# A change to a kernel

A Trainium2 kernel in raw Bass. Each change is traced through the code before it is run; then its result is given, and at the end why.

## The inputs

From the reference program:

~~~python
D_MODEL = 2048
BATCH = 1
SEQ = 256
DEPTH = 1
DEC_BATCH = 8
DEC_SEQ = 4
PAST_LEN = 2048
PAGE_SIZE = 128
D_MIX = D_MODEL
D_MLSTM = D_MIX // 2
N_HEADS = 4
HEAD_DIM = D_MLSTM // N_HEADS
D_CONV = D_MIX - D_MLSTM
CONV_WIDTH = 31
D_FF = 5632
CHUNK = 64
EPS = 1e-6
FFN_RES = 0.5
D_IN = 4 * D_MLSTM + 2 * D_CONV + 2 * N_HEADS
kernel_name = "hymba_mlstm_conformerconv_macaron_step"
_drawn_inputs = setup_inputs
def setup_inputs(seed: int = 0) -> dict:
    key = jax.random.key(seed)
    ks = iter(jax.random.split(key, 40))
    nrm = lambda shape, s: jax.random.normal(next(ks), shape, jnp.float32) * s
    gain = lambda shape: 1.0 + nrm(shape, 0.05)
    Lr = DEPTH
    b_f = jnp.broadcast_to(jnp.linspace(3.0, 6.0, N_HEADS, dtype=jnp.float32), (Lr, N_HEADS)) + nrm((Lr, N_HEADS), 0.01)
    return {
        "x_prompt": nrm((BATCH, SEQ, D_MODEL), 1.0),
        "x_sample": nrm((DEC_BATCH, DEC_SEQ, D_MODEL), 1.0),
        "state_mlstm_C": nrm((Lr, DEC_BATCH, N_HEADS, HEAD_DIM, HEAD_DIM), 0.1),
        "state_mlstm_n": nrm((Lr, DEC_BATCH, N_HEADS, HEAD_DIM), 0.1),
        "state_mlstm_m": nrm((Lr, DEC_BATCH, N_HEADS), 1.0),
        "state_conv": nrm((Lr, DEC_BATCH, CONV_WIDTH - 1, D_CONV), 0.5),
        "g_ffn1_pre": gain((Lr, D_MODEL)),
        "w_ffn1_gate": nrm((Lr, D_MODEL, D_FF), D_MODEL ** -0.5),
        "w_ffn1_up": nrm((Lr, D_MODEL, D_FF), D_MODEL ** -0.5),
        "w_ffn1_down": nrm((Lr, D_FF, D_MODEL), D_FF ** -0.5),
        "g_ffn1_post": gain((Lr, D_MODEL)),
        "g_mix_pre": gain((Lr, D_MODEL)),
        "w_in": nrm((Lr, D_MODEL, D_IN), D_MODEL ** -0.5),
        "b_igate": nrm((Lr, N_HEADS), 0.1),
        "b_fgate": b_f,
        "w_dw": nrm((Lr, CONV_WIDTH, D_CONV), CONV_WIDTH ** -0.5),
        "b_dw": nrm((Lr, D_CONV), 0.02),
        "g_conv_ln": gain((Lr, D_CONV)),
        "b_conv_ln": nrm((Lr, D_CONV), 0.02),
        "w_out": nrm((Lr, D_MIX, D_MODEL), D_MIX ** -0.5),
        "g_mix_post": gain((Lr, D_MODEL)),
        "g_ffn2_pre": gain((Lr, D_MODEL)),
        "w_ffn2_gate": nrm((Lr, D_MODEL, D_FF), D_MODEL ** -0.5),
        "w_ffn2_up": nrm((Lr, D_MODEL, D_FF), D_MODEL ** -0.5),
        "w_ffn2_down": nrm((Lr, D_FF, D_MODEL), D_FF ** -0.5),
        "g_ffn2_post": gain((Lr, D_MODEL)),
    }
def setup_inputs(seed=0):
    import zlib
    import numpy as np
    out = dict(_drawn_inputs(seed))
    spreads = {}
    factors = {'b_dw': 3.473, 'b_conv_ln': 7.614, 'g_ffn2_post': 3.455}
    for name, (base, spread) in spreads.items():
        noise = np.random.default_rng([zlib.crc32(name.encode()), seed]).standard_normal(out[name].shape)
        drawn = base * np.exp(spread * noise) if base else spread * noise
        out[name] = __import__('jax').numpy.asarray(drawn.astype(out[name].dtype))
    for name, factor in factors.items():
        out[name] = (out[name] * factor).astype(out[name].dtype)
    return out
~~~

## The kernel

This version passes the check below. Parts that the changes do not touch are left out, as marked.

~~~python
from contextlib import ExitStack
import concourse.bass as bass
import concourse.mybir as mybir
import numpy as np
F32 = mybir.dt.float32
F32R = mybir.dt.float32r
ALU = mybir.AluOpType
ACT = mybir.ActivationFunctionType
AX_X = mybir.AxisListType.X
P = 128
D_MODEL = 2048
D_FF = 5632
SEQ = 256
NB, NT = 8, 4
NS = NB * NT
TOK = SEQ + NS
H, DH = 4, 256
DC = DH // P
# ... lines 19 to 22 left out
EPS = 1e-6
XC = D_MODEL // P
CC = D_CONV // P
CH = 8
SLOTS = 4
PIECE = CH * P
FF_HALVES = (24, 20)
HEAD_TILES = 12
LOOK = 3
# ... lines 32 to 38 stand in the diff
FFN_PIECES = sum(UP_PIECES) + sum(DOWN_PIECES)
FFN_TILES = sum(2 * n + XC for n in FF_HALVES)
GATE_P, GATE_T = FFN_PIECES, FFN_TILES
HEAD_P, HEAD_T = GATE_P + XC // CH, GATE_T + 1
OUT_P, OUT_T = HEAD_P + H * HEAD_TILES * XC // CH, HEAD_T + H * HEAD_TILES
FFN2_P, FFN2_T = OUT_P + XC * XC // CH, OUT_T + XC
PIECES = FFN2_P + FFN_PIECES
# ... lines 46 to 51 left out
R_BM, R_EM, R_GK, R_WI, ROWS = 0, TOK, 2 * TOK, 3 * TOK, 3 * TOK + NS
# ... lines 53 to 61 left out
TAP_PAIRS = (4, 3, 3, 4)
TAPS_FROM = (13, 10, 10, 10)
LATE = (3, 0, 0, 3)
MIX_FROM = (FIRST - 1) * XC // CH
# ... lines 66 to 77 left out
TILE_KINDS = tile_kinds()
def tile_of(h, kind):
    return HEAD_T + TILE_KINDS.index((h, kind))
SPARE_BANK = {4: 5, 5: 6, GATE_T: 5, tile_of(0, "k0"): 6, FFN2_T + 4: 5, FFN2_T + 5: 6}
def tile_bank(T):
    return SPARE_BANK.get(T, T % 4)
# ... lines 84 to 89 stand in the diff
class Chain:
    def __init__(self, eng, sem):
        self.eng, self.sem, self.base, self.k, self.i, self.per = eng, sem, 0, 0, None, 0
    def link(self, ins):
        ins.then_inc(self.sem, 1)
        self.k += 1
        self.eng.wait_ge(self.sem, at(self.base + self.k, self.per, self.i))
    def enter(self, i, per):
        self.base, self.k, self.i, self.per = self.base + self.k, 0, i, per
    def leave(self, times):
        assert self.k == self.per, (self.k, self.per)
        self.base, self.k, self.i, self.per = self.base + self.per * times, 0, None, 0
def hybrid_layer_kernel(nc, stream, x_in, vecs, gate_vec, c_in, n_in, conv_in,
                        y_out, cp_out, np_out, cs_out, ns_out, m_out, conv_out):
    with ExitStack() as ctx:
        def sb(name, shape, dt=F32):
            return ctx.enter_context(nc.sbuf_tensor(name, shape, dt))
        def sem(name):
            return ctx.enter_context(nc.semaphore(name))
# ... lines 109 to 113 left out
        vec = sb("vec", [P, VEC])
        ones = sb("ones", [P, P])
        ident = sb("ident", [P, P])
        rstd = sb("rstd", [P, TOK])
# ... lines 118 to 123 stand in the diff
        pad_bytes = -(-4 * PADT // 32) * 32
        def place(name, shape, dt=F32, where=None):
            t = nc.alloc_sbuf_tensor_at(name, shape, dt, offset=where if where is not None else arena[0])
            if where is None:
# ... lines 128 to 151 left out
        rows = place("rows", [H, ROWS])
# ... lines 153 to 183 left out
        rowc = ssq[0:H, :]
        ysum = rpost
# ... lines 186 to 192 stand in the diff
        hi_ready = sem("hi_ready")
        lo_ready = [sem(f"lo_ready{s}") for s in range(SLOTS)]
        piece_done = sem("piece_done")
        tile_evicted = sem("tile_evicted")
# ... lines 197 to 204 stand in the diff
        pads_ready, az_ready, e_ready, e1_ready, ln_ready = (sem("pads_ready"), sem("az_ready"), sem("e_ready"),
                                                             sem("e1_ready"), sem("ln_ready"))
# ... lines 207 to 223 left out
        c_landed, out_stored, small_stored = sem("c_landed"), sem("out_stored"), sem("small_stored")
# ... lines 225 to 233 left out
        def gain(name, c):
            k = GAINS.index(name) * XC + c
            return vec[:, k:k + 1]
# ... lines 237 to 253 left out
        def _(sp):
            sp.dma_start(vec[:, :], vecs).then_inc(vec_landed, 16)
            for what, n in (("w", 0), ("x", 0), ("w", 1), ("x", 1), ("w", 2), ("w", 3), ("x", 2), ("x", 3)):
                if what == "w":
                    sp.dma_start(raw[:, n, :], stream[n]).then_inc(landed[n], 16)
                else:
                    sp.dma_start(x[:, 4 * n:4 * n + 4, :], x_in[:, 4 * n:4 * n + 4, :]).then_inc(x_landed[n], 16)
            with sp.Fori(1, PIECES // SLOTS) as m:
                for s in range(SLOTS):
                    sp.wait_ge(lo_ready[s], m * 1)
                    sp.dma_start(raw[:, s, :], stream[m * SLOTS + s]).then_inc(landed[s], 16)
# ... lines 265 to 275 stand in the diff
            sp.wait_ge(cp_stored, 16 * H)
            sp.wait_ge(small_stored, 32)
        @block.tensor
        def _(pe):
            def tile_start(T, per, i):
                if i is None and T in SPARE_BANK:
                    return
                if i is not None or T >= 4:
                    pe.wait_ge(tile_evicted, at(T - 7 if i is None and T - 4 in SPARE_BANK else T - 3, per, i))
# ... lines 285 to 304 left out
            def project_first(T, g, x_from):
                for t in range(FIRST):
                    tile_start(T + t, 0, None)
                for f in range(FIRST * XC):
# ... lines 309 to 314 left out
                    last = multiply(T + t, g + n, j, k, xh, xl, k == 0, k == XC - 1)
                    if j == CH - 1:
                        last.then_inc(piece_done, 1)
# ... lines 318 to 325 stand in the diff
                    if k == 0:
                        tile_start(T + t, tper, i)
# ... lines 328 to 330 left out
                    last = multiply(T + t, g + f // CH, f % CH, k, hh, hl, k == 0, k == n_chunks - 1)
                    if f % CH == CH - 1:
                        last.then_inc(piece_done, 1)
            def ffn(g, T, h_from, x_from, sums):
                for half, n in enumerate(FF_HALVES):
# ... lines 336 to 344 stand in the diff
                        start = 2
                    with pe.Fori(start, n // 2) as i:
                        for q in range(4):
                            project(T + q, g + 2 * q, 4, 8, i)
                    T, g = T + 2 * n, g + UP_PIECES[half]
                    tiles = 4 if half == 0 else 8
                    with pe.Fori(0, XC // tiles) as i:
                        down(T, g, 0, tiles, n, tiles, tiles * n // CH, i, h_from)
                    T, g, h_from = T + XC, g + DOWN_PIECES[half], h_from + n
                return g, T
# ... lines 355 to 365 stand in the diff
                    pe.wait_ge(args_ready, 1)
                    pe.wait_ge(rows_ready, 4)
                    pe.wait_ge(tile_evicted, tile_of(0, "k0") + 1)
# ... lines 369 to 373 left out
                pe.matmul(bank[5][:, 0:half], pick, rows[:, 0:half], start=True, stop=True).then_inc(rowsT_done, 1)
# ... lines 375 to 485 left out
            def between(p, j):
                for h in range(H):
# ... lines 488 to 500 left out
                        attend(h)
# ... lines 502 to 510 stand in the diff
                    ln_squares()
            for p in range(MIX_FROM, MIX):
# ... lines 513 to 516 left out
                for j in range(CH):
                    k = p % 2 * CH + j
                    last = multiply(T, g, j, k, xh, xl, k == 0, k == XC - 1)
# ... lines 520 to 555 left out
            for q in range(4):
                for n in range(DC):
                    last = multiply(OUT_T + q, OUT_P + 7, DC * q + n, early + n, mh, ml, False, n == DC - 1)
# ... lines 559 to 561 left out
            def out_half(T, g, lo, i):
                piece_start(g, 8, i)
                for j in range(CH):
                    if lo:
                        last = multiply_conv(T, g, j, j, j == CH - 1)
                    else:
                        last = multiply(T, g, j, j, mh, ml, j == 0, False)
                last.then_inc(piece_done, 1)
            with pe.Fori(1, XC // 4) as i:
                for q in range(4):
                    tile_start(OUT_T + q, 4, i)
# ... lines 573 to 585 stand in the diff
                if g >= PIECES:
                    return
                act.wait_ge(landed[g % SLOTS], at(16 * (g // SLOTS + 1), 16 * per // SLOTS, i))
# ... lines 589 to 598 stand in the diff
                        if splits[p] == c:
                            split_hi(g + p)
                    if n_new is None:
                        act.wait_ge(x_landed[c // 4], 16)
                    else:
                        act.wait_ge(x_new, n_new + c + 1)
                    act.activation(xh[:, c, :], x[:, c, :], ACT.Copy, scale=gain(pre, c)).then_inc(x_hi, 1)
                    if n_new is not None or c % 2:
                        act.activation(y[:, c, :], x[:, c, :], ACT.Square).then_inc(xsq_ready, 1)
            def ffn(g, T, f_from, sq_from, norm_at):
                for half, n in enumerate(FF_HALVES):
                    def gate_up(i, T, f, k, before, after):
                        for p in before:
                            split_hi(p, 8, i)
                        act.wait_ge(tile_evicted, at(T + 1, 4, i))
                        if i is not None or f >= 1:
                            act.wait_ge(gated, at(f, 2, i))
                        act.activation(scr[:, 2, :], scr[:, f % 2, :], ACT.Sigmoid).then_inc(sig_ready, 1)
                        for p in after:
                            split_hi(p, 8, i)
                        act.wait_ge(h_f32, at(f + 1, 2, i))
                        act.activation(hh[:, k, :], scr[:, 4, :], ACT.Copy).then_inc(h_hi, 1)
# ... lines 621 to 627 stand in the diff
                        gate_up(None, T + 6, f_from + 3, 3, (g + 17,), (g + 18,))
                    with act.Fori(2 - 2 * half, n // 2) as i:
                        for jj in range(2):
                            g4 = g + 4 * jj
                            gate_up(i, T + 2 * jj, f_from + jj, i * 2 + jj, (g4 + 3, g4 + 4), (g4 + 5, g4 + 6))
                    T, g = T + 2 * n, g + UP_PIECES[half]
# ... lines 634 to 662 stand in the diff
            def gate_logs():
                act.wait_ge(az_ready, 1)
                act.activation(gt[:, 3, :], gt[:, 2, :], ACT.Exp, scale=-1.0).then_inc(e_ready, 1)
# ... lines 666 to 765 left out
            def ln_part(p):
# ... lines 767 to 783 left out
                if p in (97, 98):
                    n = p - 97
                    act.wait_ge(piece_done, OUT_P)
                    act.wait_ge(ln_silu, 4 * (n + 1))
                    act.activation(xh[:, 4 * n:4 * n + 4, :], yc[:, 4 * n:4 * n + 4, :], ACT.Copy).then_inc(ln_hi, 1)
# ... lines 789 to 795 stand in the diff
                    gate_rows()
# ... lines 797 to 802 left out
                for h in range(H):
                    conv_part(h, p - CONV_AT[h])
                    head_part(h, p - KEYS_AT[h])
# ... lines 806 to 830 stand in the diff
            link = chain.link
            def split_lo(g, per=0, i=None):
                if g >= PIECES or not dve_splits(g):
                    return
# ... lines 835 to 850 stand in the diff
                                         in1=xh[:, c, :].bitcast(F32), op0=ALU.mult, op1=ALU.subtract)\
                   .then_inc(x_ready, 1)
            def x_operands(g, pre, n_x, splits):
                for c in range(XC):
                    for p in splits:
# ... lines 856 to 887 stand in the diff
                while n:
                    ins = dve.tensor_tensor(y[:, 0:n, :], y[:, 0:n, :], y[:, n:2 * n, :], ALU.add)
                    if n > 1:
                        link(ins)
                    else:
                        ins.then_inc(xsq_sum, 1)
                    n //= 2
            def evict_scaled(T, tper, i, out, k=None):
                src = bank[tile_bank(T)][:, 0:TOK]
                if k is None:
                    ins = dve.tensor_tensor(out, src, rstd[:, :], ALU.mult)
                else:
                    ins = dve.scalar_tensor_tensor(out=out, in0=src, scalar=k, in1=rstd[:, :], op0=ALU.mult,
# ... lines 901 to 903 left out
            def ffn(g, T, f_from, norm_at):
                for half, n in enumerate(FF_HALVES):
                    def gate_up(i, T, f, k, done, before, between):
                        for p in before:
                            split_lo(p, 8, i)
                        dve.wait_ge(piece_done, at(done[0], 8, i))
                        evict_scaled(T, 4, i, scr[:, f % 2, :])
                        for p in between:
                            split_lo(p, 8, i)
                        dve.wait_ge(piece_done, at(done[1], 8, i))
                        evict_scaled(T + 1, 4, i, scr[:, 3, :])
                        dve.wait_ge(gated, at(f + 1, 2, i))
                        dve.tensor_tensor(scr[:, 4, :], scr[:, 5 + f % 2, :], scr[:, 3, :], ALU.mult).then_inc(h_f32, 1)
                        dve.wait_ge(h_hi, at(f + 1, 2, i))
                        dve.tensor_tensor(hl[:, k, :], scr[:, 4, :], hh[:, k, :].bitcast(F32), ALU.subtract)\
# ... lines 919 to 926 stand in the diff
                        gate_up(None, T + 6, f_from + 3, 3, (g + 14, g + 16), (), (g + 18,))
                    with dve.Fori(2 - 2 * half, n // 2) as i:
                        for jj in range(2):
                            g4 = g + 4 * jj
                            gate_up(i, T + 2 * jj, f_from + jj, i * 2 + jj, (g4 + 2, g4 + 4), (g4 + 4,), (g4 + 6,))
                    T, g = T + 2 * n, g + UP_PIECES[half]
                    tiles = 4 if half == 0 else 8
                    per = tiles * n // CH
                    loops = XC // tiles
                    with dve.Fori(0, loops if g + per * loops < PIECES else loops - 1) as i:
                        down_body(g, T, tiles, n, per, i, half, 0)
                    if g + per * loops >= PIECES:
                        down_body(g + per * (loops - 1), T + tiles * (loops - 1), tiles, n, per, None, half,
                                  tiles * (loops - 1))
                    T, g, f_from = T + XC, g + DOWN_PIECES[half], f_from + n
            def down_body(g, T, tiles, n, per, i, half, d0):
                t = 0
                for p in range(per):
                    split_lo(g + p + LOOK, per, i)
                    if (p + 1) * CH >= (t + 1) * n:
                        dve.wait_ge(piece_done, at(g + p + 1, per, i))
                        out = y[:, at(d0 + t, tiles, i), :]
                        src = bank[(T + t) % 4][:, 0:TOK]
                        if half == 0:
                            ins = dve.tensor_copy(out, src)
                        else:
                            ins = dve.tensor_tensor(out, src, out, ALU.add)
                        ins.then_inc(tile_evicted, 1)
                        t += 1
            def evict(p):
# ... lines 957 to 965 left out
                elif kind[0] == "b":
                    if 2 * h + j:
                        dve.wait_ge(sigb_ready, 2 * h + j)
                    ins = dve.tensor_tensor(scr[:, 1, :], src, rstd[:, :], ALU.mult)
                elif kind[0] == "k":
                    ins = dve.scalar_tensor_tensor(out=qkvo[:, 1, j, :], in0=src, scalar=DH ** -0.5, in1=rstd[:, :],
                                                   op0=ALU.mult, op1=ALU.mult)
                elif kind[0] == "v":
                    ins = dve.tensor_tensor(qkvo[:, 2, j, :], src, rstd[:, :], ALU.mult)
                elif kind[0] == "q":
                    ins = dve.tensor_tensor(qkvo[:, 0, j, :], src, rstd[:, :], ALU.mult)
                else:
                    if 2 * h + j:
                        dve.wait_ge(osig_ready, 2 * h + j)
                    ins = dve.tensor_tensor(scr[:, 3, :], src, rstd[:, :], ALU.mult)
                ins.then_inc(tile_evicted, 1)
            dve.wait_ge(vec_landed, 16)
# ... lines 983 to 993 stand in the diff
            dve.tensor_tensor(g_in, gates[0:H, 0:TOK], rstd[0:H, :], ALU.mult)
            dve.tensor_tensor(g_f, gates[32:32 + H, 0:TOK], rstd[32:32 + H, :], ALU.mult).then_inc(tile_evicted, 1)
            dve.wait_ge(tile_evicted, GATE_T + 1)
# ... lines 997 to 1205 left out
            for t in range(4):
                if t < 3:
                    dve.wait_ge(out0_done, t + 1)
                else:
                    dve.wait_ge(piece_done, OUT_P + 8)
                out_evict(t, None)
            with dve.Fori(1, XC // 4) as i:
                for p in range(8):
                    split_lo(OUT_P + p + LOOK, 8, i)
# ... lines 1215 to 1228 stand in the diff
                if g >= PIECES or dve_splits(g):
                    return
                pool.wait_ge(hi_ready, at(g + 1, per, i))
                pool.tensor_tensor(wlo[:, g % SLOTS, :], raw[:, g % SLOTS, :], whi[:, g % SLOTS, :].bitcast(F32),
                                   ALU.subtract).then_inc(lo_ready[g % SLOTS], 1)
            def clear_ssq(k):
                if k:
# ... lines 1236 to 1258 stand in the diff
                        pool.wait_ge(sig_ready, at(f + 1, 2, i))
                        pool.tensor_tensor(scr[:, 5 + f % 2, :], scr[:, f % 2, :], scr[:, 2, :], ALU.mult)\
                            .then_inc(gated, 1)
                        split_lo(after, 8, i)
                    if half == 0:
                        gate_up(None, f_from, g + 11, g + 13)
                        gate_up(None, f_from + 1, g + 12, g + 14)
                        gate_up(None, f_from + 2, g + 15, g + 16)
                        gate_up(None, f_from + 3, g + 17, g + 18)
                    with pool.Fori(2 - 2 * half, n // 2) as i:
                        for jj in range(2):
                            gate_up(i, f_from + jj, g + 4 * jj + 3, g + 4 * jj + 5)
                    T, g = T + 2 * n, g + UP_PIECES[half]
                    tiles = 4 if half == 0 else 8
                    per = tiles * n // CH
# ... lines 1274 to 1291 stand in the diff
            pool.wait_ge(pool_chain, 1)
            pool.affine_select(out=ident[:, :], in_=ident[:, :], compare_op=ALU.not_equal, fill=1.0, base=0,
                               pattern=[[-1, P]], channel_multiplier=1).then_inc(consts_ready, 1)
            for c in range(XC):
                for p in START_SPLITS:
                    if START_SPLITS[p] == c:
                        split_lo(p)
                if c % 2 == 0:
                    pool.wait_ge(x_landed[c // 4], 16)
# ... lines 1301 to 1307 stand in the diff
            pool.memset(lfm[:, :], -3.0e38)
            pool.memset(igp[:, :], 0.0)
# ... lines 1310 to 1367 left out
            for p in range(MIX_FROM, MIX + 8):
                split_lo(HEAD_P + p + LOOK)
                if p == 9:
                    pool.wait_ge(norm_sum, 3)
                    pool.memset(wt[:, SEQ + P:SEQ + P + NS], 0.0).then_inc(wz_ready, 1)
# ... lines 1373 to 1379 left out
            pool.wait_ge(nn_ready, H)
# ... lines 1381 to 1399 stand in the diff
    out = chunks[flat[:, :, 1], :, flat[:, :, 0], :]
    return np.ascontiguousarray(out.transpose(0, 2, 1, 3)).reshape(len(flat), P, PIECE)
def _order(tiles, first):
    return [(t, k) for k in range(XC) for t in tiles[:first]] + [(t, k) for t in tiles[first:] for k in range(XC)]
def _ffn_pieces(gate, up, down):
# ... lines 1405 to 1407 left out
    for n in FF_HALVES:
        tiles = [t for f in range(f0, f0 + n) for t in (f, up_tile + f)]
# ... lines 1410 to 1423 left out
    per = D_MLSTM // P
    q0, k0, v0, o0, a0, b0 = (n * per for n in range(6))
    firsts = {"a": a0, "b": b0, "k": k0, "v": v0, "q": q0, "o": o0}
    tiles = [firsts[kind[0]] + DC * h + int(kind[1]) for h, kind in TILE_KINDS]
# ... lines 1428 to 1473 left out
~~~

## The check

Each version is built for the chip and then run in the instruction-level simulator with its race detector on. The run must end, and the outputs must be finite and agree with the reference within bounds. A version can fail by a data race, a semaphore race, a deadlock, NaN or inf, wrong values, a read of memory that it has not written, or a refusal by the build. The simulator fills memory that was never written with NaN and refuses most reads of bytes that still belong to an earlier tile.

## Change 1, to the kernel above

~~~diff
--- before.py
+++ after.py
@@ -32,7 +32,10 @@
 SQ_BUFS = 2
 START_SPLITS = {0: 0, 1: 1, 2: 3, 3: 5, 4: 8, 5: 10, 6: 12, 7: 14, 8: 15, 9: 15}
 NEXT_SPLITS = {4: 4, 5: 6, 6: 8, 7: 10, 8: 12, 9: 14}
-NEXT_LOW = {4: 6, 5: 9, 6: 10, 7: 13, 8: 14, 9: 16}
+NEXT_LOW = {4: 6, 5: 8, 6: 10, 7: 12, 8: 14, 9: 16}
+LAST_GROUPS = ((0, 4), (4, 8), (8, 10), (10, 12))
+LAST_POOL = ((12, 14), (14, 16))
+BLOCKS = (0, P, TOK - P)
 FIRST = 4
 UP_PIECES = [2 * n * XC // CH for n in FF_HALVES]
 DOWN_PIECES = [XC * n // CH for n in FF_HALVES]
@@ -84,6 +87,9 @@
 def dve_splits(g):
     if HEAD_P + MIX_FROM + LOOK <= g < HEAD_P + MIX + 8:
         return g - HEAD_P - LOOK in DVE_LO
+    for start in (GATE_P, FFN2_P):
+        if start + 4 <= g <= start + 9:
+            return True
     return g % 2 == 0
 def at(base, per, i):
     return base if i is None else i * per + base
@@ -118,6 +124,9 @@
         rpost = sb("rpost", [P, TOK])
         ssq = sb("ssq", [P, TOK])
         warm = sb("warm", [P, 8])
+        nvar = sb("nvar", [P, 4])
+        nsd = sb("nsd", [P, 4])
+        nfac = sb("nfac", [P, 4])
         sq = sb("sq", [P, 2, TOK])
         scr = sb("scr", [P, 7, TOK])
         arena = [-(-nc.sbuf_base // 32) * 32]
@@ -186,7 +195,8 @@
         qct = sq[:, :, :].rearrange("p a t -> p (a t)")[:, 0:2 * DH]
         hm = sq
         kv4 = cpr[:, :, :].rearrange("p c e -> p (c e)").rearrange("p (a c m) -> p a c m", a=2, c=DC)
-        bank = [ctx.enter_context(nc.psum_tensor(f"bank{i}", [P, 512], F32)) for i in range(8)]
+        psum = ctx.enter_context(nc.psum_tensor("bank", [P, 8, 512], F32))
+        bank = [psum[:, i, :] for i in range(8)]
         landed = [sem(f"piece_landed{s}") for s in range(SLOTS)]
         x_landed = [sem(f"x_landed{c}") for c in range(4)]
         vec_landed, small_landed = sem("vec_landed"), sem("small_landed")
@@ -197,8 +207,11 @@
         consts_ready = sem("consts_ready")
         x_hi, x_ready, x_new = sem("x_hi"), sem("x_ready"), sem("x_new")
         sq_ready, ssq_added, ssq_clear = sem("sq_ready"), sem("ssq_added"), sem("ssq_clear")
-        xsq_ready, xsq_sum, t_ready, rpost_ready = sem("xsq_ready"), sem("xsq_sum"), sem("t_ready"), sem("rpost_ready")
+        xsq_ready, xsq_sum, t_ready = sem("xsq_ready"), sem("xsq_sum"), sem("t_ready")
         norm_sum, norm_var, norm_sd = sem("norm_sum"), sem("norm_var"), sem("norm_sd")
+        norm_fac, norm_row, rstd_ready, rpost_ready = (sem("norm_fac"), sem("norm_row"), sem("rstd_ready"),
+                                                       sem("rpost_ready"))
+        y_scaled, y_new, y_pool, pool_t = sem("y_scaled"), sem("y_new"), sem("y_pool"), sem("pool_t")
         sig_ready, gated, h_f32, h_hi, h_ready = (sem("sig_ready"), sem("gated"), sem("h_f32"),
                                                   sem("h_hi"), sem("h_ready"))
         dve_chain, pool_chain = sem("dve_chain"), sem("pool_chain")
@@ -265,11 +278,14 @@
             for g in range(PIECES // SLOTS * SLOTS, PIECES):
                 sp.wait_ge(lo_ready[g % SLOTS], g // SLOTS)
                 sp.dma_start(raw[:, g % SLOTS, :], stream[g]).then_inc(landed[g % SLOTS], 16)
-            groups = ((0, 4), (4, 8), (8, 12), (12, 14), (14, 16))
-            for a, b in groups:
-                sp.wait_ge(x_new, 2 * XC + b)
+            for n, (a, b) in enumerate(LAST_GROUPS):
+                sp.wait_ge(y_new, n + 1)
                 sp.dma_start(y_out[:, a:b, :], x[:, a:b, :]).then_inc(out_stored, 16)
-            sp.wait_ge(out_stored, 16 * len(groups))
+                if 0 < n <= len(LAST_POOL):
+                    c, d = LAST_POOL[n - 1]
+                    sp.wait_ge(y_pool, n)
+                    sp.dma_start(y_out[:, c:d, :], x[:, c:d, :]).then_inc(out_stored, 16)
+            sp.wait_ge(out_stored, 16 * (len(LAST_GROUPS) + len(LAST_POOL)))
             sp.wait_ge(m_stored, 32)
             sp.wait_ge(conv_stored, 16 * H)
             sp.wait_ge(cs_stored, 16 * H)
@@ -318,8 +334,27 @@
             def keep_warm(n, out=bank[5]):
                 for _ in range(n):
                     pe.matmul(out[:, 0:P], ones[:, :], ones[:, :], start=True, stop=True)
-            def column_sums(out, src):
-                pe.matmul(out, ones[:, :], src, start=True, stop=True).then_inc(norm_sum, 1)
+            def token_sums(src, first, last):
+                for c, lo in enumerate(BLOCKS):
+                    mm = pe.matmul(bank[7][:, c:c + 1], src[:, lo:lo + P], ones[:, 0:1], start=first and c == 0,
+                                   stop=last, skip_group_check=True)
+                if last:
+                    mm.then_inc(norm_sum, 1)
+            def norm_row_to(k, banks):
+                pe.wait_ge(norm_fac, k + 1)
+                for b in banks:
+                    for c, (lo, n) in enumerate(((0, P), (P, P), (2 * P, NS))):
+                        mm = pe.matmul(bank[b][:, lo:lo + n], nfac[:, c:c + 1].broadcast_to([P, P]),
+                                       ident[:, P - n:P], start=True, stop=True)
+                    mm.then_inc(norm_row, 1)
+            def post_norm(stage, k, banks, idle):
+                pe.wait_ge(ssq_added, SQ_BUFS + (XC - 1) * (stage + 1))
+                token_sums(ssq, True, False)
+                keep_warm(idle)
+                pe.wait_ge(sq_ready, XC * (stage + 1))
+                token_sums(sq[:, 1, :], False, True)
+                keep_warm(idle)
+                norm_row_to(k, banks)
             def down(T, g, per_tile, tiles, n_chunks, tper, gper, i, h_from):
                 for f in range(tiles * n_chunks):
                     t, k = divmod(f, n_chunks)
@@ -336,9 +371,11 @@
                     start = 0
                     if half == 0:
                         def square_sum(k):
-                            if k == CH - 1:
+                            if k == 10:
                                 pe.wait_ge(xsq_sum, sums)
-                                column_sums(bank[4][:, 0:TOK], y[:, 0, :])
+                                token_sums(y[:, 0, :], True, True)
+                            if k == XC - 1:
+                                norm_row_to(2 * sums - 2, (4,))
                         project_first(T, g, x_from)
                         for q in range(FIRST, 2 * FIRST):
                             project(T + q, g + 2 * q, 0, 0, None, square_sum if q == FIRST else None)
@@ -355,11 +392,8 @@
             pe.wait_ge(consts_ready, 1)
             keep_warm(16)
             ffn(0, 0, 0, 0, 1)
+            post_norm(0, 1, (4,), 4)
             keep_warm(8)
-            pe.wait_ge(ssq_added, SQ_BUFS + XC)
-            column_sums(bank[4][:, 0:TOK], ssq[:, :])
-            keep_warm(20)
-            pe.wait_ge(norm_var, 2)
             project_first(GATE_T, GATE_P, XC)
             def broadcast_rows(h):
                 if h == 0:
@@ -502,9 +536,11 @@
                     b = updates.get((k - LATE[h], j))
                     if b is not None:
                         update_memory(h, b)
-                if (p, j) == (MIX_FROM, CH - 1):
+                if (p, j) == (MIX_FROM + 1, 2):
                     pe.wait_ge(xsq_sum, 2)
-                    column_sums(bank[4][:, 0:TOK], y[:, 0, :])
+                    token_sums(y[:, 0, :], True, True)
+                if (p, j) == (MIX_FROM + 1, CH - 1):
+                    norm_row_to(2, (4,))
                 if (p, j) == (88, 5):
                     ln_mean()
                 if (p, j) == (92, 2):
@@ -573,13 +609,10 @@
                     out_half(OUT_T + q, OUT_P + q, False, i)
                 for q in range(4):
                     out_half(OUT_T + q, OUT_P + 4 + q, True, i)
+            post_norm(1, 3, (4,), 4)
             keep_warm(8)
-            pe.wait_ge(ssq_added, SQ_BUFS + 2 * XC)
-            column_sums(bank[4][:, 0:TOK], ssq[:, :])
-            keep_warm(20)
             ffn(FFN2_P, FFN2_T, sum(FF_HALVES), 2 * XC, 3)
-            pe.wait_ge(ssq_added, SQ_BUFS + 3 * XC)
-            column_sums(bank[4][:, 0:TOK], ssq[:, :])
+            post_norm(2, 5, (4, 5), 4)
         @block.scalar
         def _(act):
             def split_hi(g, per=0, i=None):
@@ -589,10 +622,14 @@
                 if g >= SLOTS or i is not None:
                     act.wait_ge(piece_done, at(g - 3, per, i))
                 act.activation(whi[:, g % SLOTS, :], raw[:, g % SLOTS, :], ACT.Copy).then_inc(hi_ready, 1)
+            def sqrt_table(k):
+                act.activation(warm[:, k:k + 1], ones[:, 0:1], ACT.Sqrt)
             def norm_root(k, scale):
-                act.activation(warm[:, k:k + 1], ones[:, 0:1], ACT.Sqrt)
                 act.wait_ge(norm_var, k + 1)
-                act.activation(scr[:, 6, :], scr[:, 5, :], ACT.Sqrt, scale=scale).then_inc(norm_sd, 1)
+                act.activation(nsd[:, 0:3], nvar[:, 0:3], ACT.Sqrt, scale=scale).then_inc(norm_sd, 1)
+            def copy_rstd(k, rows):
+                act.wait_ge(norm_row, rows)
+                act.activation(rstd[:, :], bank[4][:, 0:TOK], ACT.Copy).then_inc(rstd_ready, 1)
             def x_operands(g, pre, n_new, splits):
                 for c in range(XC):
                     for p in splits:
@@ -621,7 +658,9 @@
                     if half == 0:
                         split_hi(g + 10)
                         split_hi(g + 11)
+                        sqrt_table(norm_at)
                         norm_root(norm_at, 1.0)
+                        copy_rstd(norm_at, norm_at + 1)
                         gate_up(None, T, f_from, 0, (g + 12,), (g + 13,))
                         gate_up(None, T + 2, f_from + 1, 1, (), (g + 14,))
                         gate_up(None, T + 4, f_from + 2, 2, (g + 15,), (g + 16,))
@@ -634,29 +673,35 @@
                     tiles = 4 if half == 0 else 8
                     per = tiles * n // CH
                     loops = XC // tiles
-                    last = g + per * loops == PIECES
-                    with act.Fori(0, loops - last) as i:
-                        down_body(g, T, tiles, n, per, i, half, sq_from, 0)
-                    if last:
-                        d = tiles * (loops - 1)
-                        down_body(g + per * (loops - 1), T + d, tiles, n, per, None, half, sq_from + d, d)
+                    if half == 0:
+                        with act.Fori(0, loops) as i:
+                            down_body(g, T, tiles, n, per, i, half, 0, 0, norm_at)
+                    else:
+                        for i in range(loops):
+                            d = tiles * i
+                            down_body(g + per * i, T + d, tiles, n, per, None, half, sq_from, d, norm_at + 1)
                     T, g, f_from = T + XC, g + DOWN_PIECES[half], f_from + n
-            def down_body(g, T, tiles, n, per, i, half, sq_from, d0):
+            def down_body(g, T, tiles, n, per, i, half, sq_from, d0, norm_at):
                 t = 0
                 for p in range(per):
                     split_hi(g + p + LOOK, per, i)
                     if (p + 1) * CH >= (t + 1) * n:
                         if half == 1:
-                            act.wait_ge(tile_evicted, at(T + t + 1, tiles, i))
-                            act.wait_ge(ssq_added, at(SQ_BUFS + sq_from + t - 1, tiles, i))
-                            act.activation(sq[:, (sq_from + t) % 2, :], y[:, at(d0 + t, tiles, i), :],
-                                           ACT.Square).then_inc(sq_ready, 1)
+                            c = d0 + t
+                            if c == XC - 1:
+                                sqrt_table(norm_at)
+                            act.wait_ge(tile_evicted, T + t + 1)
+                            act.wait_ge(ssq_added, SQ_BUFS + sq_from + c - 1)
+                            act.activation(sq[:, c % 2, :], y[:, c, :], ACT.Square).then_inc(sq_ready, 1)
+                            if norm_at == 5:
+                                act.activation(y[:, c, :], y[:, c, :], ACT.Copy, scale=gain("g_ffn2_post", c))\
+                                   .then_inc(y_scaled, 1)
                         t += 1
             act.wait_ge(vec_landed, 16)
             x_operands(0, "g_ffn1_pre", None, START_SPLITS)
             ffn(0, 0, 0, 0, 0)
+            norm_root(1, 4.0)
             split_hi(GATE_P + 3)
-            norm_root(1, 4.0)
             x_operands(GATE_P, "g_mix_pre", 0, NEXT_SPLITS)
             split_hi(GATE_P + 10)
             act.dma_start(upad[:, :, DEC_AT:UP_W], conv_in[0]).then_inc(hist_landed, 16)
@@ -789,7 +834,9 @@
             for p in range(MIX_FROM, MIX + 8):
                 split_hi(HEAD_P + p + LOOK)
                 if p == MIX_FROM:
+                    sqrt_table(2)
                     norm_root(2, 1.0)
+                    copy_rstd(2, 3)
                 if p == 9:
                     gate_logs()
                 if p == 12:
@@ -806,25 +853,32 @@
                     gate_part(h, p - GATE_O_AT[h])
             def out_squares(t, first, i):
                 act.wait_ge(tile_evicted, at(OUT_T + t + 1, 4, i))
-                n = XC + t
-                act.wait_ge(ssq_added, at(SQ_BUFS + n - 1, 4, i))
+                act.wait_ge(ssq_added, at(SQ_BUFS + XC - 1 + t - 1, 4, i))
                 if first:
                     act.wait_ge(mix_ready, 2 * H)
-                act.activation(sq[:, n % 2, :], y[:, at(t, 4, i), :], ACT.Square).then_inc(sq_ready, 1)
+                act.activation(sq[:, t % 2, :], y[:, at(t, 4, i), :], ACT.Square).then_inc(sq_ready, 1)
             for t in range(4):
                 out_squares(t, True, None)
-            with act.Fori(1, XC // 4) as i:
+            with act.Fori(1, XC // 4 - 1) as i:
                 for p in range(8):
                     split_hi(OUT_P + p + LOOK, 8, i)
                     if p >= 4:
                         out_squares(p - 4, False, i)
+            for p in range(8):
+                split_hi(OUT_P + p + LOOK, 8, XC // 4 - 1)
+                if p == 7:
+                    sqrt_table(3)
+                if p >= 4:
+                    out_squares(p - 4, False, XC // 4 - 1)
+            norm_root(3, 1.0)
             split_hi(FFN2_P + 3)
-            norm_root(3, 1.0)
             x_operands(FFN2_P, "g_ffn2_pre", XC, NEXT_SPLITS)
             act.wait_ge(cs_stored, 16 * H)
             act.wait_ge(cp_stored, 16 * H)
-            ffn(FFN2_P, FFN2_T, sum(FF_HALVES), 2 * XC, 4)
+            ffn(FFN2_P, FFN2_T, sum(FF_HALVES), 2 * (XC - 1), 4)
             norm_root(5, 4.0)
+            act.wait_ge(norm_row, 7)
+            act.activation(rpost[:, :], bank[5][:, 0:TOK], ACT.Copy).then_inc(rpost_ready, 1)
         @block.vector
         def _(dve):
             chain = Chain(dve, dve_chain)
@@ -835,16 +889,12 @@
                 dve.wait_ge(hi_ready, at(g + 1, per, i))
                 dve.tensor_tensor(wlo[:, g % SLOTS, :], raw[:, g % SLOTS, :], whi[:, g % SLOTS, :].bitcast(F32),
                                   ALU.subtract).then_inc(lo_ready[g % SLOTS], 1)
-            def norm_factor(k, out):
+            def norm_factor(k):
                 dve.wait_ge(norm_sum, k + 1)
-                dve.tensor_scalar(scr[:, 5, :], bank[4][:, 0:TOK], 1.0 / D_MODEL, EPS, ALU.mult, ALU.add)\
+                dve.tensor_scalar(nvar[:, 0:3], bank[7][:, 0:3], 1.0 / D_MODEL, EPS, ALU.mult, ALU.add)\
                    .then_inc(norm_var, 1)
                 dve.wait_ge(norm_sd, k + 1)
-                ins = dve.reciprocal(out[:, :], scr[:, 6, :])
-                if out is rpost:
-                    ins.then_inc(rpost_ready, 1)
-                else:
-                    link(ins)
+                dve.reciprocal(nfac[:, 0:3], nsd[:, 0:3]).then_inc(norm_fac, 1)
             def x_lo(pre, c, n_x):
                 dve.wait_ge(x_hi, n_x + c + 1)
                 dve.scalar_tensor_tensor(out=xl[:, c, :], in0=x[:, c, :], scalar=gain(pre, c),
@@ -856,32 +906,35 @@
                         if splits[p] == c:
                             split_lo(g + p)
                     x_lo(pre, c, n_x)
-            def residual(g, post, pre, n_x, n_new):
+            def residual(g, k, post, pre, n_x, n_new):
+                dve.wait_ge(norm_row, k + 1)
                 for c in range(XC + 1):
                     if c < XC:
                         for p in NEXT_LOW:
                             if NEXT_LOW[p] == c:
                                 split_lo(g + p)
+                        t = bank[6 + c % 2][:, 0:TOK]
+                        if c > 1:
+                            dve.wait_ge(x_new, n_new + c - 1)
+                        dve.scalar_tensor_tensor(out=t, in0=y[:, c, :], scalar=gain(post, c), in1=bank[4][:, 0:TOK],
+                                                 op0=ALU.mult, op1=ALU.mult).then_inc(t_ready, 1)
                         dve.wait_ge(t_ready, n_new + c + 1)
-                        dve.scalar_tensor_tensor(out=x[:, c, :], in0=scr[:, c % 4, :], scalar=gain(post, c),
-                                                 in1=x[:, c, :], op0=ALU.mult, op1=ALU.add).then_inc(x_new, 1)
+                        dve.tensor_tensor(x[:, c, :], t, x[:, c, :], ALU.add).then_inc(x_new, 1)
                     if c:
                         x_lo(pre, c - 1, n_x)
-            def last_residual(post, n_new):
-                dve.wait_ge(rpost_ready, 3)
-                mine = range(2, XC, 3)
-                theirs = 0
-                for c in range(XC):
-                    if c + 1 in mine:
-                        if c + 1 > mine[0]:
-                            dve.wait_ge(x_new, n_new + c - 1)
-                        link(dve.tensor_tensor(scr[:, 4, :], y[:, c + 1, :], rpost[:, :], ALU.mult))
-                    if c not in mine:
-                        theirs += 1
-                        dve.wait_ge(t_ready, n_new + theirs)
-                    t = scr[:, 4 if c in mine else c % 4, :]
-                    dve.scalar_tensor_tensor(out=x[:, c, :], in0=t, scalar=gain(post, c),
-                                             in1=x[:, c, :], op0=ALU.mult, op1=ALU.add).then_inc(x_new, 1)
+                for p in NEXT_LOW:
+                    if NEXT_LOW[p] >= XC:
+                        split_lo(g + p)
+            def last_residual():
+                dve.wait_ge(norm_row, 6)
+                dve.wait_ge(y_scaled, LAST_GROUPS[-1][1])
+                for n, (a, b) in enumerate(LAST_GROUPS):
+                    if n:
+                        dve.wait_ge(y_new, n)
+                    t = psum[:, 0:b - a, 0:TOK]
+                    row = bank[4][:, 0:TOK].unsqueeze(1).broadcast_to([P, b - a, TOK])
+                    link(dve.tensor_tensor(t, y[:, a:b, :], row, ALU.mult))
+                    dve.tensor_tensor(x[:, a:b, :], t, x[:, a:b, :], ALU.add).then_inc(y_new, 1)
             def square_tree(k):
                 dve.wait_ge(xsq_ready, k)
                 n = XC // 2
@@ -919,8 +972,9 @@
                            .then_inc(h_ready, 1)
                     if half == 0:
                         split_lo(g + 10)
-                        norm_factor(norm_at, rstd)
+                        norm_factor(norm_at)
                         dve.wait_ge(piece_done, g + 8)
+                        dve.wait_ge(rstd_ready, norm_at // 2 + 1)
                         gate_up(None, T, f_from, 0, (g + 8, g + 8), (), (g + 12,))
                         gate_up(None, T + 2, f_from + 1, 1, (g + 8, g + 8), (), (g + 14,))
                         gate_up(None, T + 4, f_from + 2, 2, (g + 10, g + 12), (), (g + 16,))
@@ -983,11 +1037,12 @@
             x_operands(0, "g_ffn1_pre", 0, START_SPLITS)
             square_tree(XC)
             ffn(0, 0, 0, 0)
-            norm_factor(1, rpost)
-            residual(GATE_P, "g_ffn1_post", "g_mix_pre", XC, 0)
+            norm_factor(1)
+            residual(GATE_P, 1, "g_ffn1_post", "g_mix_pre", XC, 0)
             square_tree(2 * XC)
             split_lo(GATE_P + 10)
-            norm_factor(2, rstd)
+            norm_factor(2)
+            dve.wait_ge(rstd_ready, 2)
             dve.wait_ge(piece_done, HEAD_P + MIX_FROM)
             g_in, g_f, g_az, g_e, g_ln, g_lf, g_arg = (gt[:, k, :] for k in range(7))
             gates = bank[tile_bank(GATE_T)]
@@ -1215,14 +1270,14 @@
                     if p >= 4:
                         dve.wait_ge(piece_done, at(OUT_P + p + 1, 8, i))
                         out_evict(p - 4, i)
-            norm_factor(3, rpost)
-            residual(FFN2_P, "g_mix_post", "g_ffn2_pre", 2 * XC, XC)
+            norm_factor(3)
+            residual(FFN2_P, 3, "g_mix_post", "g_ffn2_pre", 2 * XC, XC)
             square_tree(3 * XC)
             dve.wait_ge(cs_stored, 16 * H)
             dve.wait_ge(cp_stored, 16 * H)
             ffn(FFN2_P, FFN2_T, sum(FF_HALVES), 4)
-            norm_factor(5, rpost)
-            last_residual("g_ffn2_post", 2 * XC)
+            norm_factor(5)
+            last_residual()
         @block.gpsimd
         def _(pool):
             def split_lo(g, per=0, i=None):
@@ -1236,23 +1291,11 @@
                     pool.wait_ge(norm_sum, 2 * k)
                 pool.memset(ssq[:, :], 0.0).then_inc(ssq_clear, 1)
                 pool.wait_ge(ssq_clear, k + 1)
-            def add_sq(n, per=0, i=None):
-                pool.wait_ge(sq_ready, at(n + 1, per, i))
-                pool.tensor_tensor(ssq[:, :], ssq[:, :], sq[:, n % 2, :], ALU.add).then_inc(ssq_added, 1)
-                pool.wait_ge(ssq_added, at(SQ_BUFS + n + 1, per, i))
-            def times_rpost(n_new, c):
-                if n_new + c >= 4:
-                    pool.wait_ge(x_new, n_new + c - 3)
-                pool.tensor_tensor(scr[:, c % 4, :], y[:, c, :], rpost[:, :], ALU.mult).then_inc(t_ready, 1)
-            def residual(g, k, n_new):
-                pool.wait_ge(rpost_ready, k + 1)
-                for c in range(XC + 1):
-                    for p in NEXT_LOW:
-                        if NEXT_LOW[p] == c:
-                            split_lo(g + p)
-                    if c < XC:
-                        times_rpost(n_new, c)
-            def ffn(g, T, f_from, sq_from, k):
+            def add_sq(stage, t, per=0, i=None):
+                pool.wait_ge(sq_ready, at(XC * stage + t + 1, per, i))
+                pool.tensor_tensor(ssq[:, :], ssq[:, :], sq[:, t % 2, :], ALU.add).then_inc(ssq_added, 1)
+                pool.wait_ge(ssq_added, at(SQ_BUFS + (XC - 1) * stage + t + 1, per, i))
+            def ffn(g, T, f_from, stage, k):
                 for half, n in enumerate(FF_HALVES):
                     def gate_up(i, f, before, after):
                         split_lo(before, 8, i)
@@ -1274,18 +1317,20 @@
                     loops = XC // tiles
                     if half == 0:
                         clear_ssq(k)
-                    with pool.Fori(0, loops if g + per * loops < PIECES else loops - 1) as i:
-                        down_body(g, tiles, n, per, i, half, sq_from)
-                    if g + per * loops >= PIECES:
-                        down_body(g + per * (loops - 1), tiles, n, per, None, half, sq_from + tiles * (loops - 1))
+                    if half == 0:
+                        with pool.Fori(0, loops) as i:
+                            down_body(g, tiles, n, per, i, half, stage, 0)
+                    else:
+                        for i in range(loops):
+                            down_body(g + per * i, tiles, n, per, None, half, stage, tiles * i)
                     T, g, f_from = T + XC, g + DOWN_PIECES[half], f_from + n
-            def down_body(g, tiles, n, per, i, half, sq_from):
+            def down_body(g, tiles, n, per, i, half, stage, d0):
                 t = 0
                 for p in range(per):
                     split_lo(g + p + LOOK, per, i)
                     if (p + 1) * CH >= (t + 1) * n:
-                        if half == 1:
-                            add_sq(sq_from + t, tiles, i)
+                        if half == 1 and d0 + t < XC - 1:
+                            add_sq(stage, d0 + t)
                         t += 1
             pool.memset(ident[:, :], 0.0).then_inc(pool_chain, 1)
             pool.memset(ones[:, :], 1.0).then_inc(ssq_added, SQ_BUFS)
@@ -1301,7 +1346,6 @@
                     pool.tensor_tensor(y[:, c, :], x[:, c, :], x[:, c, :], ALU.mult).then_inc(xsq_ready, 1)
             ffn(0, 0, 0, 0, 0)
             split_lo(GATE_P + 3)
-            residual(GATE_P, 0, 0)
             pool.dma_start(gv[:, :], gate_vec).then_inc(small_landed, 16)
             pool.dma_start(n0[:, :, :, :], n_in).then_inc(small_landed, 16)
             pool.memset(lfb[:, :], 0.0)
@@ -1381,19 +1425,25 @@
             pool.dma_start(ns_out, nns[:, :, :, :]).then_inc(small_stored, 16)
             pool.dma_start(np_out, nnp[:, :, :]).then_inc(small_stored, 16)
             for t in range(4):
-                add_sq(XC + t)
-            with pool.Fori(1, XC // 4) as i:
+                add_sq(1, t)
+            with pool.Fori(1, XC // 4 - 1) as i:
                 for p in range(8):
                     split_lo(OUT_P + p + LOOK, 8, i)
                     if p >= 4:
-                        add_sq(XC + p - 4, 4, i)
+                        add_sq(1, p - 4, 4, i)
+            for p in range(8):
+                split_lo(OUT_P + p + LOOK, 8, XC // 4 - 1)
+                if 4 <= p < 7:
+                    add_sq(1, p - 4, 4, XC // 4 - 1)
             split_lo(FFN2_P + 3)
-            residual(FFN2_P, 1, XC)
-            ffn(FFN2_P, FFN2_T, sum(FF_HALVES), 2 * XC, 2)
-            pool.wait_ge(rpost_ready, 3)
-            for c in range(XC):
-                if c % 3 != 2:
-                    times_rpost(2 * XC, c)
+            ffn(FFN2_P, FFN2_T, sum(FF_HALVES), 2, 2)
+            pool.wait_ge(rpost_ready, 1)
+            pool.wait_ge(y_scaled, XC)
+            for n, (a, b) in enumerate(LAST_POOL):
+                row = rpost[:, :].unsqueeze(1).broadcast_to([P, b - a, TOK])
+                pool.tensor_tensor(y[:, a:b, :], y[:, a:b, :], row, ALU.mult).then_inc(pool_t, 1)
+                pool.wait_ge(pool_t, n + 1)
+                pool.tensor_tensor(x[:, a:b, :], y[:, a:b, :], x[:, a:b, :], ALU.add).then_inc(y_pool, 1)
 def _pieces(w, order):
     chunks = w.reshape(w.shape[0] // P, P, w.shape[1] // P, P)
     flat = np.array(order).reshape(-1, CH, 2)
~~~

### Trace

1. Hunks in order.
- Constants: `NEXT_LOW` retimed; `LAST_GROUPS`, `LAST_POOL` and `BLOCKS` added.
- `dve_splits`: pieces `start + 4` to `start + 9` go to DVE for `GATE_P` and `FFN2_P`.
- SBUF: `nvar`, `nsd`, `nfac`, each [128,4]. PSUM: one [128,8,512] tensor cut into `bank`.
- Semaphores: `norm_fac`, `norm_row`, `rstd_ready`, `y_scaled`, `y_new`, `y_pool`, `pool_t`.
- SP: final stores follow `y_new` and `y_pool`.
- PE: `token_sums` (bank 7, columns 0 to 2), `norm_row_to` (banks 4 and 5), `post_norm`, and moved hooks.
- ACT: `sqrt_table`, small roots, `copy_rstd`, half-1 down loops unrolled, in-place scaling of y.
- DVE: small `norm_factor`; `residual` through banks 6 and 7; `last_residual` through banks 0 to 3.
- Pool: `residual` removed, 15 adds per stage, tail on chunks 12 to 15.

2. Token sums. `start=first and c == 0`: the Trainium skill's PSUM page says the starting matmul clears the bits of the whole bank on the quadrants written, and M=128 covers all four. Columns 1 and 2 then overwrite, and the second pass of `post_norm` adds. `keep_warm` writes bank 5, another bank. `BLOCKS` = 0, 128, 160, so block 2 covers tokens 160 to 287. In `norm_row_to` the NS part uses `ident[:, 96:128]`, giving rows 96 to 127 of column 2, tokens 256 to 287. The mapping is right.

3. Norm counts. `norm_row` reaches 1, 2, 3, 4, 5 and then 6 and 7. Waits: `copy_rstd` at 1, 3, 5; `residual` at 2 and 4; `last_residual` at 6; the ACT copy to `rpost` at 7. `rstd_ready` waits are 1, 2 and 4//2+1 = 3. These agree.

4. Squares. `ssq_added` starts at 2 and gains 15 per stage, so `post_norm` waits for 17, 32 and 47. For c=15 of stage 0 ACT waits for 2+0+14 = 16, so tiles 0 to 13 have been added, including tile 13, which shared `sq[:, 1, :]`. PE reads tile 15 after `sq_ready` 16. Stage 1 uses 2+15+c-1 and stage 2 uses `sq_from` 30, likewise consistent.

5. Can the temporaries in banks 6 and 7 meet PE? `SPARE_BANK` puts `FFN2_T + 5` in bank 6, but PE starts it after the hook `norm_row_to(2 * sums - 2, (4,))` of the preceding tile, which waits on a `norm_fac` that DVE raises after the residual. For `tile_of(0, "k0")` the order in `tile_kinds` is left out; a tile beyond the first three head tiles would follow `norm_row_to(2, (4,))` or lie near it. No verdict rests there. The two-source ops each have one PSUM tensor input, as required.

6. Tail. `t` for four chunks covers banks 0 to 3, while the row is bank 4 and ACT reads bank 5. `link` separates the write of t from its read, and `y_new` separates groups. `LAST_POOL` chunks are disjoint from DVE's 0 to 11. Stores total 4+2, matching the final wait.

7. Piece ownership. Numbers: `UP_PIECES` = 96 and 80, `DOWN_PIECES` = 48 and 40, so `FFN_PIECES` = 264 = `GATE_P`; `HEAD_P` = 266; `OUT_P` = 266+96 = 362; `FFN2_P` = 394. The new range covers 268 to 273 and 398 to 403. In `residual`, DVE calls `split_lo(g + p)` for p = 4 to 9, with p=9 in the trailing loop. Both parities are therefore split there, replacing Pool's removed share.

8. Does that transition order progress? `split_hi(g+4)` stands before ACT's c=4 and needs piece g consumed, which needs x chunks 0 and 1; DVE issues those by its c=2. DVE's own `split_lo(g+4)` stands at c=6. Piece 9: ACT at c=14 needs piece 5 consumed, which needs chunks 10 and 11 (by DVE c=12) and the lo of piece 5 (c=8). No cycle here.

9. `dve_splits` is also evaluated inside rolled loops. Pool's `split_lo(g, per, i)` tests `if g >= PIECES or dve_splits(g): return` on the base g; only the wait uses `at(g + 1, per, i)`. Parity survived that, because `per` is even. Does a range test survive it? It does not wherever a base lies within 398 to 403 while i is nonzero.

10. Bases used by loops. Out-projection loops: `OUT_P + p + LOOK`, 365 to 372, outside. Down loops of the first FFN: half 1 begins at 224, with bases up to 246 on DVE, outside. Second FFN, half 0: g = `FFN2_P` = 394, `pool.Fori(2 - 2 * half, n // 2)` = i from 2 to 11, with `gate_up(i, f_from + jj, g + 4 * jj + 3, g + 4 * jj + 5)`. Bases are 397, 399 (jj=0) and 401, 403 (jj=1).

11. By hand, i=2: base 397 is odd and outside the range, so Pool splits piece 397+16 = 413. Base 399 is inside, so `dve_splits(399)` is True and Pool returns; piece 415 is not split. Bases 401 and 403 return too; pieces 417 and 419 are not split. A middle trip, i=6, loses 447, 449, 451; the last, i=11, loses 487, 489, 491.

12. Does DVE take them? Its loop call is `gate_up(i, ..., (g4 + 2, g4 + 4), (g4 + 4,), (g4 + 6,))`. The split bases are `g4 + 4` and `g4 + 6`: 398, 400, 402, 404. All are even, so none is 399, 401 or 403. The prologue reaches g+18 = 412 only. Thirty pieces therefore get no low part from either engine. The first FFN has g=0, so its bases 5, 7, 9 are outside both ranges and that phase works.

13. Consequence. The missing instructions also carried `.then_inc(lo_ready[g % SLOTS], 1)`. Piece 415 is in slot 3. SP's reload for piece 419 is `sp.wait_ge(lo_ready[s], m * 1)` with m = 104, needing 104 increments for pieces 3, 7, ..., 415. Piece 415 never supplies one, and the later slot-3 piece 419 is itself unlanded, so the count stays at 103. SP stops there, in order, and loads nothing further; ACT then waits on `landed`, PE on its pieces. Nothing else increments `lo_ready[3]` in the printed code. PE's own piece wait is left out, but SP's wait alone never ends.

14. Weighing. Steps 2 to 6 and 8 show no fault in what is printed. Steps 9 to 13 give a stop that is certain on every schedule: the second FFN's half-0 loop leaves odd pieces with no splitter, so the run should hang with SP waiting on `lo_ready[3]`. No build refusal or earlier wrong read was found to precede it.

Verdict before the run: it deadlocks (chance of passing: 3 in 100).

### Result

The version deadlocked.

~~~text
DeadlockException: Deadlock detected!
simulate(): machine quiescent with 42 timeline(s) still parked — deadlock:
  core 0 I-11147: parked on SemWait { wait: SyncWait { sync_type: semaphore, id: 115, ant_name: Some("piece_done"), wait_mode: sem_ge_reg, wait_value: None, wait_reg: Some("DVE_tmp_11144") }, receive_overhead_ns: 7 }
  core 0 I-12135: parked on SemWait { wait: SyncWait { sync_type: semaphore, id: 138, ant_name: Some("sig_ready"), wait_mode: sem_ge_reg, wait_value: None, wait_reg: Some("Pool_tmp_12132") }, receive_overhead_ns: 35 }
  core 0 I-12319: parked on SemWait { wait: SyncWait { sync_type: semaphore, id: 114, ant_name: Some("lo_ready3"), wait_mode: sem_ge_reg, wait_value: None, wait_reg: Some("SP_SP___fori_103_i_snap_106") }, receive_overhead_ns: 0 }
  core 0 I-6003: parked on SemWait { wait: SyncWait { sync_type: semaphore, id: 114, ant_name: Some("lo_ready3"), wait_mode: sem_ge_reg, wait_value: None, wait_reg: Some("PE_tmp_5922") }, receive_overhead_ns: 29 }
[cut]
~~~

## Trying a fix

Steps 9 to 13 found it: `lo_ready3`, on which SP and PE are parked, lacks the increment of piece 415, base 399 with i=2. The range test must apply only where the base is the piece itself, so both `split_lo` functions pass their loop index.

~~~diff
--- before.py
+++ after.py
@@ -85,9 +85,9 @@
 def tile_bank(T):
     return SPARE_BANK.get(T, T % 4)
-def dve_splits(g):
+def dve_splits(g, i=None):
     if HEAD_P + MIX_FROM + LOOK <= g < HEAD_P + MIX + 8:
         return g - HEAD_P - LOOK in DVE_LO
     for start in (GATE_P, FFN2_P):
-        if start + 4 <= g <= start + 9:
+        if i is None and start + 4 <= g <= start + 9:
             return True
     return g % 2 == 0
@@ -885,5 +885,5 @@
             link = chain.link
             def split_lo(g, per=0, i=None):
-                if g >= PIECES or not dve_splits(g):
+                if g >= PIECES or not dve_splits(g, i):
                     return
                 dve.wait_ge(hi_ready, at(g + 1, per, i))
@@ -1282,5 +1282,5 @@
         def _(pool):
             def split_lo(g, per=0, i=None):
-                if g >= PIECES or dve_splits(g):
+                if g >= PIECES or dve_splits(g, i):
                     return
                 pool.wait_ge(hi_ready, at(g + 1, per, i))
~~~

Bases 399, 401 and 403 become odd pieces for Pool on every trip, while `residual`, with no index, keeps 268 to 273 and 398 to 403 on DVE. No piece gains two splitters, because both engines ask the same question. The risk lies in what the deadlock hid: the second FFN's unrolled half and the tail. The counts there, 47 for `ssq_added`, 7 for `norm_row` and 96 for `out_stored`, agree, so a pass is likely. Chance of passing: 88 in 100.

The patched version passed the check.

The pass confirms the cause: with the index passed, Pool's looped bases 399, 401 and 403 split by parity again, and the rest of the second FFN and the tail, which the deadlock had hidden, ran clean in the simulator; the patched version was not run on a chip. The patch cures the fault, adds no wait beyond the one on `hi_ready` that each restored subtract carries, and gives up no part of the change. The try's reason that both engines ask the same question is too short: in the half-1 down loops Pool passes the piece with no index and DVE passes the base with one. They still agree there, because `per` is 20 and no piece of those loops lies in either range. The printed code shows no other place to mend.

## Why change 1 failed

The rule comes from the code: each piece's low part needs exactly one engine, whose subtract carries the increment of `lo_ready[g % SLOTS]`. Before the change the rolled gate-up loops were safe because Pool calls `split_lo` there only at odd bases and DVE only at even ones, so parity of the base names exactly the engine that calls. The range names DVE for 399, 401 and 403, which DVE's loop never passes. A chip would hang too, by the code: no instruction makes the missing increment (not run).

The trace in hindsight. The forecast was right. Steps 9 to 12 decided it by comparing each loop's bases with the range; recounted, three lost pieces over ten trips make thirty, and 103 against 104 holds. Step 9's "wherever" is too wide: at the even bases 398, 400 and 402 parity names DVE anyway, so only the odd bases change owner.

Step 13 is false in "ACT then waits on `landed`". At i = 2, jj = 1, ACT splits 417 and 418, then waits for `tile_evicted` to reach `FFN2_T + 11`. That needs piece 415 multiplied, so ACT never reaches the wait for 419.

Step 13 left PE's wait open as left out; the message names `lo_ready3`. Step 5 guessed about the order of the head tiles. The patched version keeps the norm, tail and transition code, so its pass settles the doubts of steps 2 to 8 for the simulator only.

To carry over. When an ownership test is added or changed in a helper also called from rolled loops, evaluate it on the base index each engine passes there, and check that every piece of every trip still has exactly one owner.
